# A change to a kernel

A Trainium2 kernel in Tile. Each change is traced through the code before it is run; then its result is given, and at the end why.

## The inputs

From the reference program:

~~~python
D_MODEL = 2048
BATCH = 1
SEQ = 256
DEPTH = 1
ATTN_HEADS = 8
HEAD_DIM = 128
ATTN_WIDTH = ATTN_HEADS * HEAD_DIM
CONV_WIDTH = D_MODEL // 2
CONV_K = 3
MOBA_BLOCK = 256
MOBA_TOP_K = 3
QUERY_CHUNK = 64
D_FF = 4 * D_MODEL
PLE_DIM = 256
RMS_EPS = 1e-6
IN_SIZES = (ATTN_WIDTH, ATTN_WIDTH, ATTN_WIDTH, CONV_WIDTH, CONV_WIDTH, CONV_WIDTH, D_MODEL, D_MODEL)
IN_COLS = sum(IN_SIZES)
kernel_name = 'hybrid_moba_shortconv_block'
_drawn_inputs = setup_inputs
def setup_inputs(seed: int = 0) -> dict:
    key = jax.random.key(seed)
    ks = jax.random.split(key, 16)
    f32 = jnp.float32
    def nrm(k, shape, scale):
        return jax.random.normal(k, shape, f32) * scale
    def gain(k, shape):
        return 1.0 + 0.05 * jax.random.normal(k, shape, f32)
    return {
        'x': nrm(ks[0], (BATCH, SEQ, D_MODEL), 1.0),
        'p': nrm(ks[1], (DEPTH, BATCH, SEQ, PLE_DIM), 1.0),
        'g_mix': gain(ks[2], (DEPTH, D_MODEL)),
        'w_in': nrm(ks[3], (DEPTH, D_MODEL, IN_COLS), D_MODEL ** -0.5),
        'g_q': gain(ks[4], (DEPTH, HEAD_DIM)),
        'g_k': gain(ks[5], (DEPTH, HEAD_DIM)),
        'w_conv': nrm(ks[6], (DEPTH, CONV_K, CONV_WIDTH), CONV_K ** -0.5),
        'w_attn_out': nrm(ks[7], (DEPTH, ATTN_WIDTH, D_MODEL), ATTN_WIDTH ** -0.5),
        'w_conv_out': nrm(ks[8], (DEPTH, CONV_WIDTH, D_MODEL), CONV_WIDTH ** -0.5),
        'w_o': nrm(ks[9], (DEPTH, D_MODEL, D_MODEL), D_MODEL ** -0.5),
        'g_mlp': gain(ks[10], (DEPTH, D_MODEL)),
        'w_up': nrm(ks[11], (DEPTH, D_MODEL, D_FF), D_MODEL ** -0.5),
        'w_down': nrm(ks[12], (DEPTH, D_FF, D_MODEL), D_FF ** -0.5),
        'g_ple': gain(ks[13], (DEPTH, D_MODEL)),
        'w_ple_gate': nrm(ks[14], (DEPTH, D_MODEL, D_MODEL), D_MODEL ** -0.5),
        'w_ple_proj': nrm(ks[15], (DEPTH, PLE_DIM, D_MODEL), PLE_DIM ** -0.5),
    }
def setup_inputs(seed=0):
    import zlib
    import numpy as np
    out = dict(_drawn_inputs(seed))
    spreads = {}
    factors = {'g_q': 8.0, 'g_k': 8.0, 'g_ple': 23.076}
    for name, (base, spread) in spreads.items():
        noise = np.random.default_rng([zlib.crc32(name.encode()), seed]).standard_normal(out[name].shape)
        drawn = base * np.exp(spread * noise) if base else spread * noise
        out[name] = __import__('jax').numpy.asarray(drawn.astype(out[name].dtype))
    for name, factor in factors.items():
        out[name] = (out[name] * factor).astype(out[name].dtype)
    return out
~~~

## The kernel

This version passes the check below. Parts that the changes do not touch are left out, as marked.

~~~python
from contextlib import ExitStack
import concourse.bass as bass
import concourse.tile as tile
from concourse import mybir
from concourse.masks import make_causal_mask, make_identity
from concourse._compat import with_exitstack
F32 = mybir.dt.float32
F32R = mybir.dt.float32r
BF16 = mybir.dt.bfloat16
AF = mybir.ActivationFunctionType
ALU = mybir.AluOpType
AX = mybir.AxisListType
PSUM = bass.MemoryType.PSUM
N_SLOT = 44
N_PART = 8
P = 128
S = 256
D = 2048
NT = S // P
HEADS = 8
HD = 128
CW = 512
KU = 4
UNIT = 2048
HALF = UNIT // 2
EPS = 1e-6
SCALE = HD ** -0.5
MASKED = -3.0e38
G_MIX, G_MLP, G_PLE, G_Q, G_K, W_CONV = 0, 16, 32, 48, 49, 50
N_VEC = W_CONV + 24
@with_exitstack
def hybrid_block_kernel(ctx: ExitStack, tc: tile.TileContext, ins: dict, out: bass.AP):
    nc = tc.nc
    const = ctx.enter_context(tc.tile_pool(name="const", bufs=1))
    wp = ctx.enter_context(tc.tile_pool(name="wp", bufs=N_PART))
    bp = ctx.enter_context(tc.tile_pool(name="bp", bufs=N_SLOT))
    sm = ctx.enter_context(tc.tile_pool(name="sm", bufs=2))
    pp = ctx.enter_context(tc.tile_pool(name="pp", bufs=1, space=PSUM))
    dram = ctx.enter_context(tc.tile_pool(name="dram", bufs=1, space=bass.MemoryType.DRAM))
    def slot(shape, dtype, name):
        return bp.tile(shape, dtype, tag="slot", name=name)
    banks = {"acc": [0, 1, 2, 3, 4, 5], "tr": [6, 7]}
    def psum(kind, shape, name):
        i = banks[kind].pop(0)
        banks[kind].append(i)
        return pp.tile(shape, F32, tag=f"b{i}", name=name)
    def bank(name):
        return psum("acc", [P, CW], name)
    ordered = [False]
    last_split = {}
    def behind(ins):
        prev = last_split[ins.ins.engine]
        order = mybir.DependencyInfo(mybir.DependencyClass.NoSync, mybir.DependencyReason.DATA)
        tc.add_manual_dep(ins.ins, prev, order, reason="behind")
    def inorder(ins):
        return tc.keep_in_program_order(ins) if ordered[0] else ins
    def act(*args, **kw):
        return inorder(nc.scalar.activation(*args, **kw))
    def mm(*args, **kw):
        return inorder(nc.tensor.matmul(*args, **kw))
    ordered_loads = [True]
    def load(*args):
        dma = nc.sync.dma_start(*args)
        return tc.keep_in_program_order(dma) if ordered[0] or ordered_loads[0] else dma
    class vec_ops:
        def __getattr__(self, name):
            return lambda *args, **kw: inorder(getattr(nc.vector, name)(*args, **kw))
    dve = vec_ops()
    vec = const.tile([P, N_VEC], F32, name="vec")
    nc.scalar.dma_start(vec, ins["vec"])
    zero = const.tile([P, CW], BF16, name="zero")
    dve.memset(zero, 0.0)
    idle = psum("tr", [P, CW], "idle")
    for _ in range(9):
        mm(idle, zero[:, :P], zero, start=True, stop=True)
    half = const.tile([P, 8], F32, name="half")
    dve.memset(half, -0.5)
    warm = const.tile([P, 8], F32, name="warm")
    act(warm, half, AF.Copy)
    ident = const.tile([P, P], F32, name="ident")
    make_identity(nc, ident)
    ones = const.tile([P, P], F32, name="ones")
# ... lines 83 to 87 left out
    def col(i):
        return vec[:, i:i + 1]
    def rsqrt_mean(dst, sumsq, n, k):
        dve.tensor_scalar(dst, sumsq, 1.0 / n, EPS, op0=ALU.mult, op1=ALU.add)
        nc.gpsimd.tensor_tensor(dst, dst, half[:, :k], op=ALU.pow)
    def high(hi, src):
        act(hi, src, AF.Copy)
    def low(lo, src, hi):
        dve.tensor_sub(lo, src, hi.bitcast(F32))
    def split(hi, lo, src, gain=None):
        if gain is None:
            pair = act(hi, src, AF.Copy), dve.tensor_sub(lo, src, hi.bitcast(F32))
            last_split.update((i.ins.engine, i.ins.name) for i in pair)
        else:
            act(hi, src, AF.Copy, scale=gain)
            dve.scalar_tensor_tensor(lo, src, gain, hi.bitcast(F32), op0=ALU.mult, op1=ALU.subtract)
    def xsplit(xs, k, src, gain=None, room=None):
        x = slot([P, 2, S], F32R, "x") if room is None else room
        split(x[:, 0, :], x[:, 1, :], src, gain)
        xs[k] = x
    pending = []
    def run_pending(n):
        for _ in range(min(n, len(pending))):
            pending.pop(0)()
    def split_half(raw, step=HALF, between=None):
        hi = wp.tile([P, HALF], F32R, tag="hi", name="w_hi")
        lo = wp.tile([P, HALF], F32R, tag="lo", name="w_lo")
        for i in range(0, HALF, step):
            if between:
                between(i // step)
            split(hi[:, i:i + step], lo[:, i:i + step], raw[:, i:i + step])
        return hi, lo
    def load_unit(w):
        raw = wp.tile([P, UNIT], F32, tag="raw", name="raw", bufs=4)
        load(raw, w)
        return [split_half(raw[:, h * HALF:(h + 1) * HALF]) for h in range(2)]
    def load_half(w):
        raw = wp.tile([P, HALF], F32, tag="raw", name="raw", bufs=4)
        load(raw, w)
        return split_half(raw)
    def load_rows(w):
        raw = wp.tile([P, UNIT], F32, tag="raw", name="raw", bufs=4)
        load(raw.rearrange("p (n f) -> p n f", n=4), w.rearrange("n p f -> p n f"))
        src = raw.rearrange("p (n k m) -> p k n m", n=4, k=KU)
        halves = []
        for h in range(2):
            hi = wp.tile([P, HALF], F32R, tag="hi", name="w_hi")
            lo = wp.tile([P, HALF], F32R, tag="lo", name="w_lo")
# ... lines 136 to 142 left out
        ps = [bank(f"ps_{name}_{t}") for t in range(NT)]
# ... lines 144 to 155 left out
    def qkv(c, loader=load_unit):
        return [lambda u=u: loader(ins["w_qkv"][c, u]) for u in range(4)]
    def tiles(wname, n, us=range(4)):
        w = ins[wname]
        return [lambda u=u: load_rows(w[n:n + 4, :, u * CW:(u + 1) * CW]) for u in us]
    def tile_of(wt, part, i):
        return wt[i // 8][part][:, (i % 8) * P:(i % 8 + 1) * P]
    def cols(wt, xs, name, at=0, nk=16, flush=None, ps=None):
        ps = bank(f"ps_{name}") if ps is None else ps
        def high(k):
            mm(ps, tile_of(wt, 0, at + k), xs[k].rearrange("p a s -> p (a s)"), start=k == 0, stop=k == nk - 1)
        for k in range(nk - 1):
            if k == flush:
                run_pending(len(pending))
            high(k)
        for k in range(nk):
            mm(ps[:, S:], tile_of(wt, 1, at + k), xs[k][:, 0, :], start=False, stop=False)
        high(nk - 1)
        return ps
    def summed(wt, xs, name, at=0, nk=16):
        ps = bank(f"ps_{name}")
        for k in range(nk):
            for part, i in ((0, 0), (0, 1), (1, 0)):
                mm(ps[:, :S], tile_of(wt, part, at + k), xs[k][:, i, :], start=(k, part, i) == (0, 0, 0), stop=k == nk - 1 and part == 1)
        return ps
    def total(dst, ps):
        act(dst, ps[:, S:], AF.Copy)
        dve.tensor_add(dst, ps[:, :S], dst)
    def temp(name):
        return sm.tile([P, S], F32, tag="temp", name=name, bufs=10)
    def square_sum(ss, i, src):
        if i == 0:
            act(ss, src, AF.Square)
        else:
            sq = slot([P, 2, S], F32, "sq")
            act(sq, src, AF.Square)
            dve.tensor_add(ss, ss, sq)
    def rstd_columns(ss, name, n=2):
        ps = psum("tr", [P, NT], f"ps_ss_{name}")
        for t in range(NT):
            for i in range(n):
                mm(ps[:, t:t + 1], ss[:, i, t * P:(t + 1) * P], ones[:, 0:1], start=i == 0, stop=i == n - 1)
        rstd = const.tile([P, NT], F32, name=f"rstd_{name}")
        rsqrt_mean(rstd, ps, D, NT)
        return rstd
    def one_part(ss):
        dve.tensor_add(ss[:, 0, :], ss[:, 0, :], ss[:, 1, :])
    def rstd_diag(rstd, name):
        diag = slot([P, NT, P], F32, f"diag_{name}")
        for t in range(NT):
            dve.tensor_scalar_mul(diag[:, t, :], ident, rstd[:, t:t + 1])
        return diag
    def rstd_rows(diag, name, tag="rstd_row"):
        ps = psum("tr", [P, S], f"ps_rstd_{name}")
        mm(ps, ones, diag.rearrange("p t s -> p (t s)"), start=True, stop=True)
        row = const.tile([P, S], F32, tag=tag, name=f"rstd_row_{name}")
        act(row, ps, AF.Copy)
        return row
    xT, st0, xraw = {}, {}, {}
    ss0 = slot([P, 2, S], F32, "ss0")
    def load_x(u, k=None):
        if u not in xraw:
            xraw[u] = slot([P, 2, S], F32, f"x_{u}")
        src = ins["xT"][u].rearrange("p (k s) -> p k s", s=S)
        if k is None:
            load(xraw[u], src)
        else:
            load(xraw[u][:, k, :], src[:, k, :])
    def first_chunks(chunks, names):
        ps = [[bank(f"ps_{name}_{t}") for t in range(NT)] for name in names]
        wt, raw = {}, {}
        ordered[0] = True
        def load_w(k, c):
            raw[k, c] = slot([P, CW], F32, "raw_first")
            load(raw[k, c], ins["w_qkv"][chunks[c], k // KU][:, k % KU * CW:(k % KU + 1) * CW])
        def product(c, k):
            hi, lo = (p[:, k % 2 * CW:(k % 2 + 1) * CW] for p in wt[c, k // 2])
            for i, w in ((0, hi), (0, lo), (1, hi)):
                for t in range(NT):
                    mm(ps[c][t], xT[k][:, i, t * P:(t + 1) * P], w, start=k == 0 and (i, w) == (0, hi), stop=k == 15 and i == 1)
        def parts(c, k):
            if k % 2 == 0:
                wt[c, k // 2] = tuple(wp.tile([P, HALF], F32R, tag=n, name=f"w_{n}") for n in ("hi", "lo"))
            return [p[:, k % 2 * CW:(k % 2 + 1) * CW] for p in wt[c, k // 2]]
        def load_k(k):
            if k == 0:
                load_w(0, 0)
                load_x(0, 0)
                load_w(0, 1)
                load_w(0, 2)
                load_x(0, 1)
            elif k < 16:
                for c in range(3):
                    load_w(k, c)
                if k % 2 == 1 and k < 15:
                    load_x(k // 2 + 1)
        for k in range(4):
            load_k(k)
        for k in range(16):
            load_k(k + 4)
            src, gain = xraw[k // 2][:, k % 2, :], col(G_MIX + k)
            x = xT[k] = slot([P, 2, S], F32R, "x")
            w = [parts(c, k) for c in range(3)]
            if k < 4:
                high(w[0][0], raw[k, 0])
# ... lines 261 to 284 left out
    def tokens(ps, name):
        parts = []
        for t in range(NT):
            raw = slot([P, CW], F32, f"{name}_{t}")
            act(raw, ps[t], AF.Copy, scale=st0["col"][:, t:t + 1])
            parts.append(raw)
        return parts
    def qk_evac(ps, name):
        parts = tokens(ps, name)
        ssq = sm.tile([P, NT, 4], F32, tag="ssqh", name=f"ssq_{name}")
        for t in range(NT):
            junk = sm.tile([P, HD], F32, tag="junk", name="junk", bufs=1)
            for h in range(4):
                act(junk, parts[t][:, h * HD:(h + 1) * HD], AF.Square, accum_out=ssq[:, t, h:h + 1])
        rinv = sm.tile([P, NT, 4, 1], F32, tag="rinvh", name=f"rinv_{name}")
        rsqrt_mean(rinv.rearrange("p t h o -> p (t h o)"), ssq.rearrange("p t h -> p (t h)"), HD, NT * 4)
        for t in range(NT):
            for h in range(4):
                x = parts[t][:, h * HD:(h + 1) * HD]
                dve.scalar_tensor_tensor(x, x, rinv[:, t, h, :], st0["gains"][:, name[0] == "k", :], op0=ALU.mult, op1=ALU.mult)
        rows_out = turned_room(f"turned_{name}")
        for t in range(NT):
            turn_out(rows_out[t * P:(t + 1) * P, :], parts[t])
        return rows_out
    def turn_out(dst, src, room=None):
        blocks = slot(src.shape, F32, "blocks") if room is None else room
        dve.transpose(blocks, src)
        nc.gpsimd.dma_start(dst, blocks if len(dst.shape) == 2 else blocks.rearrange("t (h c) -> t h c", c=S))
    def turn_in(dst, src):
        blocks = src.rearrange("(a i) (n b j) -> b i n a j", i=32, b=4, j=32)
        for b in range(4):
            nc.gpsimd.dma_start(dst[b * 32:(b + 1) * 32].rearrange("i n (a j) -> i n a j", j=32), blocks[b])
    def turned_room(name, tokens=S, columns=CW):
        return dram.tile([tokens, columns], F32, name=name)
    attnT, heads = {}, {}
    def head(h):
        c = h // 4
        o = (h % 4) * HD
        st = {}
        def fetch():
            st["qk"] = slot([P, 2, S], F32, f"qkT_{h}")
            for i, src in enumerate((qs[c], ks[c])):
                turn_in(st["qk"][:, i:i + 1, :], src[:, o:o + HD])
        def scores():
            if h % 4 < 3:
                heads[h + 1][0]()
            qk = st["qk"]
            ps = psum("tr", [P, 3, P], f"ps_s_{h}")
            mm(ps[:, 0, :], qk[:, 0, :P], qk[:, 1, :P], start=True, stop=True)
            mm(ps[:, 1:3, :], qk[:, 0, P:], qk[:, 1, :], start=True, stop=True)
            s = slot([P, 3, P], F32, f"s_{h}")
            dve.scalar_tensor_tensor(s, ps, SCALE, mask, op0=ALU.mult, op1=ALU.add)
            nmax = sm.tile([P, NT], F32, tag="nmax", name=f"nmax_{h}")
            den = sm.tile([P, NT], F32, tag="den", name=f"den_{h}")
            for t, part in enumerate((s[:, 0, :], s[:, 1:3, :].rearrange("p a b -> p (a b)"))):
                dve.tensor_reduce(nmax[:, t:t + 1], part, axis=AX.X, op=ALU.max, negate=True)
                act(part, part, AF.Exp, bias=nmax[:, t:t + 1], accum_out=den[:, t:t + 1])
            dve.reciprocal(den, den)
            dve.tensor_scalar_mul(s[:, 0, :], s[:, 0, :], den[:, 0:1])
            dve.tensor_scalar_mul(s[:, 1:3, :], s[:, 1:3, :], den[:, 1:2])
            out = turned_room(f"turned_p_{h}", P, 3 * P)
            turn_out(out, s.rearrange("p a b -> p (a b)"))
            st["pT"] = slot([P, 3, P], F32, f"pT_{h}")
            turn_in(st["pT"], out)
        def values():
            pT = st["pT"]
            ps = psum("tr", [P, S], f"ps_o_{h}")
            mm(ps, vs[c][0][:, o:o + HD], pT[:, 0:2, :], start=True, stop=False)
            mm(ps[:, P:], vs[c][1][:, o:o + HD], pT[:, 2, :], start=False, stop=True)
            xsplit(attnT, h, ps)
        heads[h] = fetch, scores, values
    for c in range(2):
# ... lines 357 to 368 left out
        heads[4 * c][0]()
        none = lambda: None
        if c == 0:
            pending.extend((none,) * 6 + (heads[0][1], none, none, none, heads[0][2], heads[1][1]))
            pending.extend((heads[2][1], none, none, heads[3][1], heads[1][2], none))
        else:
            for h in range(4, 8):
                pending.extend((heads[h][1], heads[h - 2][2], none))
            pending.extend((heads[6][2], lambda: conv(0), lambda: conv(1), heads[7][2], lambda: conv(2), lambda: conv(3)))
    convT, turned_c = {}, {}
    def conv(j):
        u, cb = (t[:, j % 2, :] for t in turned_c[j // 2])
        y = temp("y")
        behind(act(y, u, AF.Copy, scale=col(W_CONV + 16 + j)))
        for d, w in ((1, 8), (2, 0)):
            behind(dve.scalar_tensor_tensor(y[:, d:], u[:, :S - d], col(W_CONV + w + j), y[:, d:], op0=ALU.mult, op1=ALU.add))
        behind(dve.tensor_mul(y, y, cb))
        xsplit(convT, j, y)
    def turned_tiles(parts, name, room=None):
        out = dram.tile([2, S, S], F32, name=f"turned_{name}")
        for t in range(NT):
            turn_out(out[:, t * P:(t + 1) * P, :].rearrange("h t c -> t h c"), parts[t])
        halves = []
        for i in range(2):
            halves.append(slot([P, 2, S], F32, f"{name}_{i}") if room is None else room[:, 2 * i:2 * i + 2, :])
            turn_in(halves[i], out[i])
        return halves
    for q in range(2):
        u = tokens(rows(tiles("w_in", 8 + 4 * q), xT, f"cc_{q}"), f"u_{q}")
        ps = rows(tiles("w_in", 16 + 4 * q), xT, f"cx_{q}")
        for t in range(NT):
            dve.scalar_tensor_tensor(u[t], ps[t], st0["col"][:, t:t + 1], u[t], op0=ALU.mult, op1=ALU.mult)
        u = turned_tiles(u, f"uT_{q}", wp.tile([P, 4, S], F32, tag="t", name="uT", bufs=2))
        cb = tokens(rows(tiles("w_in", 4 * q), xT, f"cb_{q}"), f"cb_{q}")
        for i, pair in enumerate(zip(u, turned_tiles(cb, f"cbT_{q}"))):
            turned_c[2 * q + i] = pair
    pending.extend([none] * 10)
    for j in range(4, 8):
        pending.extend((lambda j=j: conv(j), none))
    def transposed(n, src, done):
        ps = psum("tr", [P, 2, S], f"tr_{n}")
        for i in range(2):
            o = (n + i) % 4 * P
            for t in range(NT):
                nc.tensor.transpose(ps[:, i, t * P:(t + 1) * P], src[t][:, o:o + P], ident)
        done(n, ps)
    mT, m_raw = {}, {}
    def split_m(n, src):
        room = wp.tile([P, 2, 2, S], F32R, tag="t", name="x_m", bufs=2) if n < 4 else None
        for i in range(2):
            xsplit(mT, n + i, src[i], room=None if room is None else room[:, i])
    def fetch_m(n, src):
        m_raw[n] = [temp(f"m_{n + i}") for i in range(2)]
        for i in range(2):
            o = (n + i) % 4 * P
            turn_in(m_raw[n][i].unsqueeze(1), src[:, o:o + P])
    for c in range(4):
        gates = []
        for i in range(2):
            ps = rows(tiles("w_in", 24 + 16 * i + 4 * c), xT, f"g{i}_{c}", pops=2)
            g = [slot([P, CW], F32, f"g{i}_{c}_{t}") for t in range(NT)]
            for t in range(NT):
                act(g[t], ps[t], AF.Sigmoid, scale=st0["col"][:, t:t + 1])
            gates.append(g)
        run_pending(len(pending))
        for i, xs in enumerate((attnT, convT)):
            ps = rows(tiles("w_branch", 4 * c, range(2 * i, 2 * i + 2)), xs, f"y{i}_{c}")
            for t in range(NT):
                dve.tensor_mul(gates[i][t], ps[t], gates[i][t])
        for t in range(NT):
            dve.tensor_add(gates[0][t], gates[0][t], gates[1][t])
        if c < 3:
            rows_out = turned_room(f"turned_m_{c}")
            for t in range(NT):
                turn_out(rows_out[t * P:(t + 1) * P, :], gates[0][t], gates[1][t])
            for n in (4 * c, 4 * c + 2):
                fetch_m(n, rows_out)
                pending.extend([lambda: None] * 3 + [lambda n=n: split_m(n, m_raw[n])])
        else:
            for n in (4 * c, 4 * c + 2):
                pending.append(lambda n=n, m=gates[0]: transposed(n, m, lambda n, ps: split_m(n, [ps[:, i, :] for i in range(2)])))
    r = {}
    def add_to_r(n, src):
        dst = r[n // 2][:, n % 2, :]
        for i in range(2):
            dve.tensor_add(dst, src[:, i * S:(i + 1) * S], dst)
    for u in range(8):
        r[u] = slot([P, 2, S], F32, f"r_{u}")
        load(r[u], ins["xT"][u].rearrange("p (k s) -> p k s", s=S))
    hT = {}
    ss1 = slot([P, 2, S], F32, "ss1")
    r_kept = [dram.tile([P, 2, S], F32, tag=f"r{u}", name=f"r_kept_{u}") for u in range(8)]
    for n in range(16):
        add_to_r(n, cols(load_unit(ins["w_o"][n]), mT, f"o_{n}", flush=12))
        xsplit(hT, n, r[n // 2][:, n % 2, :], col(G_MLP + n))
        if n % 2 == 1:
            square_sum(ss1, n // 2, r[n // 2])
            if n == 15:
                one_part(ss1)
            nc.gpsimd.dma_start(r_kept[n // 2], r[n // 2])
    LEAD = 6
    N_GROUP, GROUP = 6, 4
    N_BOTH = N_GROUP * GROUP
# ... lines 472 to 476 left out
    NU = len(units)
# ... lines 478 to 480 left out
    for i in range(N_GROUP):
        for side in ((0, 1), (1, 0))[i % 2]:
            items += [(side, j) for j in range(GROUP * i, GROUP * (i + 1))]
    items += [(0, j) for j in range(N_BOTH, 32)]
    first_of, last_of, seen, run = set(), set(), set(), []
    for a, b in zip([None] + items, items):
        if a is None or a[0] != b[0]:
            first_of.add(b)
            if a:
                last_of.add(a)
    FIRST = 5
    HALVED = {(0, 0), (0, 9)}
    staged = {g: [] for g in range(-2, NU + 4)}
    g = FIRST
    for a in items:
        assert g >= 2 * a[1] + 3
        for xs in ((0, 1), (2, 3)) if a in HALVED or a[1] >= N_BOTH else ((0, 1, 2, 3),):
            staged[g] = [(a, x) for x in xs]
            g += 1
    assert g == NU - 1
    def gate_part(n, wt, ks, first):
        ps = gates[n]
        def high_part(k):
            mm(ps, wt[0][:, k % 8 * P:(k % 8 + 1) * P], hP[k].rearrange("p a s -> p (a s)"), start=first and k == ks[0], stop=not first and k == ks[-1])
        last = 2 if first else 1
        for k in ks[:-last]:
            high_part(k)
        for k in ks:
            mm(ps[:, S:], wt[1][:, k % 8 * P:(k % 8 + 1) * P], hP[k][:, 0, :], start=False, stop=False)
        for k in ks[-last:]:
            high_part(k)
    def load_raw(g):
        if g < len(units) and g not in wU:
            kind, i = units[g]
            wU[g] = [wp.tile([P, UNIT], F32, tag="raw", name="raw", bufs=4)]
            if kind == "pg":
                for k, n in enumerate(i[:2]):
                    load(wU[g][0][:, k * HALF:(k + 1) * HALF], ins["w_ple_gate"][n][:, i[2] * HALF:(i[2] + 1) * HALF])
            else:
                load(wU[g][0], ins["w_up"][i] if kind == "up" else ins["w_down"][16 * i[0] + i[1]])
    def half_tiles(name):
        return tuple(wp.tile([P, HALF], F32R, tag=t, name=f"{name}_{t}") for t in ("hi", "lo"))
    def unit_half(g, h):
        if g >= len(units):
            return (lambda: None,) * 2
        raw = wU[g][0][:, h * HALF:(h + 1) * HALF]
        hi, lo = half_tiles("w")
        wU[g].append((hi, lo))
        return lambda: high(hi, raw), lambda: low(lo, raw, hi)
    LAST = len(items) - 8
    NATIVE = set(items[LAST:-4]) | {items[-1]}
    ADDED = {items[n] for n in range(GROUP, LAST) if (n - GROUP) % (2 * GROUP) in (0, 4, 6)} | set(items[LAST:])
    def pair_part(a, n, d):
        side, j = a
        n += 16 * (j // 8) + 8 * side
        k = 2 * (j % 8) + d
        return ins["w_down"][n:n + 4, :, k * P:(k + 1) * P].rearrange("n p m -> p n m")
    BLOCKS = ((0, 0), (4, 1), (4, 0), (0, 1))
    def load_pair(a):
        raw = wp.tile([P, 4, CW], F32, tag="raw", name="raw_s", bufs=4)
        wS[a]["raw"] = raw
        for i, block in enumerate(BLOCKS):
            if i != 2 or a not in ADDED:
                load(raw[:, i, :].rearrange("p (n m) -> p n m", n=4), pair_part(a, *block))
        if a in ADDED:
            nc.gpsimd.dma_start(wS[a]["t13"], raw[:, 0:2, :], accum_op=ALU.add)
    def load_added(a):
        wS[a] = {}
        if a in ADDED:
            t = wS[a]["t13"] = wp.tile([P, 2, CW], F32, tag="t", name="t13", bufs=2)
            for i in range(2):
                load(t[:, i, :].rearrange("p (n m) -> p n m", n=4), pair_part(a, *BLOCKS[2]))
    def sum_u(j):
        a11, a12, a21, a22 = (u_raw[2 * j + k][:, t * P:(t + 1) * P] for t in range(2) for k in range(2))
        s = slot([P, 4, P], F32, "s_raw")
        dve.tensor_sub(s[:, 0, :], a21, a22)
        dve.tensor_sub(s[:, 2, :], s[:, 0, :], a11)
        dve.tensor_sub(s[:, 1, :], a11, a21)
        dve.tensor_add(s[:, 3, :], a12, s[:, 2, :])
        return s
    def evacuated(ps, name, scale=None):
        st = slot([P, CW], F32, name)
        if scale is None:
            act(st, ps, AF.Copy)
        else:
            act(st, ps, AF.Copy, scale=scale)
        return st
    def keep(w, names, hi, lo):
        for i, name in enumerate(names):
            w[name] = hi[:, i * CW:(i + 1) * CW], lo[:, i * CW:(i + 1) * CW]
    def make(a, xs, evacuate, work):
        w, j = wS[a], a[1]
        raw = w["raw"]
        flat, halves = "p a f -> p (a f)", "p (a f) -> p a f"
        fresh = None
        if 0 in xs:
            if j not in sums:
                fresh = sum_u(j)
                sums[j] = tuple(slot([P, 4, P], F32R, f"s_{i}") for i in range(2))
            sh, sl = sums[j]
            for i, name in enumerate(("S1", "S3", "S2", "S4")):
                w[name] = sh[:, i, :], sl[:, i, :]
            if a in NATIVE:
                w["S1"], w["S3"] = fresh[:, 0, :], fresh[:, 1, :]
                fresh, sh, sl = (t[:, 2:, :] for t in (fresh, sh, sl))
            hi, lo = half_tiles("b")
            keep(w, ("B11", "B22"), hi, lo)
            src = raw[:, 0:2, :].rearrange(flat)
            high(hi, src)
            evacuate()
            if fresh is not None:
                high(sh, fresh)
            low(lo, src, hi)
            if a in ADDED:
                t13 = w["t13"]
            else:
                t13 = raw[:, 0:3:2, :]
                dve.tensor_add(t13, raw[:, 0:2, :], raw[:, 2:3, :].to_broadcast([P, 2, CW]))
            w["raw13"] = t13
        if 2 in xs:
            b21 = w["B21"] = tuple(slot([P, CW], F32R, f"b21_{n}") for n in range(2))
            high(b21[0], raw[:, 3, :])
            evacuate()
            out_turned()
            fill()
            dve.tensor_add(raw[:, 1, :], raw[:, 1, :], w["raw13"][:, 0, :])
            if 0 in xs:
                low(b21[1], raw[:, 3, :], b21[0])
                dve.tensor_add(raw[:, 3, :], raw[:, 1, :], raw[:, 3, :])
                raw24 = raw[:, 1:4:2, :]
            else:
                dve.tensor_add(raw[:, 2, :], raw[:, 1, :], raw[:, 3, :])
                low(b21[1], raw[:, 3, :], b21[0])
                raw24 = raw[:, 1:3, :]
                work()
        if 0 in xs:
            if fresh is not None:
                low(sl, fresh, sh)
            if 2 not in xs:
                work()
            out_turned()
            if a in NATIVE:
                w["T1"], w["T3"] = w["raw13"][:, 0, :], w["raw13"][:, 1, :]
                fill()
            else:
                t13 = half_tiles("t13")
                keep(w, ("T1", "T3"), *t13)
                view = [t.rearrange(halves, a=2) for t in t13]
                high(view[0], w["raw13"])
                fill()
                low(view[1], w["raw13"], view[0])
        if 2 in xs:
            t24 = half_tiles("t24")
            keep(w, ("T2", "T4"), *t24)
            view = [t.rearrange(halves, a=2) for t in t24]
            high(view[0], raw24)
            fill()
            low(view[1], raw24, view[0])
    PRODUCTS = ((("P1", "A11", "B11", 0, 3), ("P3", "S4", "B22", 0, 3)),
                (("P5", "S1", "T1", 0, 3), ("P7", "S3", "T3", 0, 2)),
                (("P7", "S3", "T3", 2, 3), ("P2", "A12", "B21", 0, 3)),
                (("P6", "S2", "T2", 0, 3), ("P4", "A22", "T4", 0, 3)))
    NAMES = ("P1", "P3", "P5", "P7", "P2", "P6", "P4")
    def products(a, x):
        j = a[1]
        for name, left, b, n0, n1 in PRODUCTS[x]:
            if a in first_of and n0 == 0:
                prod[name] = pp.tile([P, CW], F32, tag=f"b{int(name[1]) - 1}", name=name)
            if left[0] == "A":
                at = slice((int(left[1]) - 1) * P, int(left[1]) * P)
                k = 2 * j + int(left[2]) - 1
                xs = [uT[k][:, h, at] if k in uT else first_half(k)[:, h, :] for h in range(2)]
            else:
                xs = wS[a][left]
            if a in NATIVE and b in ("T1", "T3"):
                if n0 == 0:
                    mm(prod[name], xs, wS[a][b], start=a in first_of, stop=a in last_of or a == items[-1])
                continue
            for n in range(n0, n1):
                mm(prod[name], xs[n == 2], wS[a][b][n == 1], start=a in first_of and n == 0, stop=(a in last_of or a == items[-1]) and n == 2)
    parts = {(side, name): dram.tile([P, CW], F32, tag=f"part_{side}_{name}", name=f"part_{side}_{name}") for side in range(2) for name in NAMES}
    stored = set()
    def store(side, name):
        st = evacuated(prod[name], "part")
        how = {"accum_op": ALU.add} if (side, name) in stored else {}
        stored.add((side, name))
        nc.gpsimd.dma_start(parts[side, name], st, **how)
    def scaled(dst, src, by, other, how=ALU.add):
        dve.scalar_tensor_tensor(dst, src, by, other, op0=ALU.mult, op1=how)
    jobs, turns_due = [], []
    def fetch_part(side, h):
        tiles = {}
        for names in (("P2", "P4"), ("P3", "P5"), ("P1", "z"), ("P7", "P6")):
            t = slot([P, 2, S], F32, "part_in")
            for i, name in enumerate(names):
                tiles[name] = t[:, i, :]
                if name != "z":
                    load(tiles[name], parts[side, name][:, h * S:(h + 1) * S])
        p1, p2, p3, p4, p5, p6, p7, z = (tiles[n] for n in ("P1", "P2", "P3", "P4", "P5", "P6", "P7", "z"))
        def first():
            act(z, p1, AF.Copy, scale=up0)
            act(p1, p1, AF.Copy, scale=up1)
        jobs.extend((
            first,
            lambda: scaled(p7, p7, up1, p1),
            lambda: scaled(p2, p2, up0, z),
            lambda: scaled(p7, p6, up1, p7),
            lambda: scaled(z, p5, up0, z, ALU.subtract),
            lambda: scaled(p4, p4, up1, p7),
            lambda: (scaled(p3, p3, up0, z), turns_due.append((4 * side + h, (p2, p4)))),
            lambda: scaled(p5, p5, up1, p7, ALU.subtract),
            lambda: (scaled(p3, p6, down0, p3), turns_due.append((4 * side + 2 + h, (p3, p5)))),
        ))
    def turn_part(u, src):
        ps = bank("ps_part").rearrange("p (i s) -> p i s", i=2)
        for i in range(2):
            for t in range(NT):
                inorder(nc.tensor.transpose(ps[:, i, t * P:(t + 1) * P], src[t][:, i * P:(i + 1) * P], ident))
        def out():
            st = slot([P, 2, S], F32, "part_out")
            act(st, ps, AF.Copy)
            nc.gpsimd.dma_start(r_kept[u], st, accum_op=ALU.add)
        turned_out.append(out)
    filling, turned_out = [], []
    def out_turned():
        while turned_out:
            turned_out.pop(0)()
    def fill(n=1):
        for _ in range(min(n, len(filling))):
            filling.pop(0)()
    firsts = {}
    def first_half(k):
        return firsts[k // 4][:, k % 4 // 2]
    def up_sum(k, st):
        a = u_raw[k] = temp("a")
        dve.tensor_add(a, st[:, :S], st[:, S:])
    def up_parts(k):
        if k in uT:
            return uT[k], u_raw[k]
        return first_half(k), u_raw[k][:, :P]
    def up_high(k):
        act(u_raw[k], u_raw[k], AF.Relu)
        fill()
        act(u_raw[k], u_raw[k], AF.Square)
        fill()
        if k % 2 or k >= 2 * N_BOTH:
            uT[k] = slot([P, 2, S], F32R, "x")
        elif k % 4 == 0:
            firsts[k // 4] = slot([P, 2, 2, P], F32R, "x_first")
        x, src = up_parts(k)
        high(x[:, 0, :], src)
    def up_low(k):
        x, src = up_parts(k)
        low(x[:, 1, :], src, x[:, 0, :])
    def enter_high(n):
        hP[n] = slot([P, 2, S], F32R, "x")
        act(hP[n][:, 0, :], r[n // 2][:, n % 2, :], AF.Copy, scale=col(G_PLE + n))
    def enter_low(n):
        x = hP[n]
        dve.scalar_tensor_tensor(x[:, 1, :], r[n // 2][:, n % 2, :], col(G_PLE + n), x[:, 0, :].bitcast(F32), op0=ALU.mult, op1=ALU.subtract)
    squares = {}
    def square(u):
        squares[u] = slot([P, 2, S], F32, "sq") if squares else ss2
        act(squares[u], r[u], AF.Square)
    def add_square(u):
        if squares[u] is not ss2:
            dve.tensor_add(ss2, ss2, squares[u])
    def dn_done(q, n, st):
        y = temp("y_dn")
        dve.tensor_add(y, st[:, :S], st[:, S:])
        dve.tensor_mul(y, y, row1)
        to = r[n // 2][:, n % 2, :]
        if n < 12:
            nc.gpsimd.dma_start(to, y, accum_op=ALU.add)
        else:
            dve.tensor_add(to, to, y)
    def load_r(u):
        r[u] = slot([P, 2, S], F32, f"r_{u}")
        nc.gpsimd.dma_start(r[u], r_kept[u])
    fetching = {53: (1, 0), 56: (1, 1), 59: (0, 0), 62: (0, 1)}
    for g in range(2):
        load_raw(g)
        for h in range(2):
            for work in unit_half(g, h):
                work()
    load_raw(2)
    made = 4
    ended = None
    for g in range(NU):
        kind, i = units[g]
        ordered[0] = g > 1
        if g in (5, 7):
            banks["acc"] = [7, 5] if g == 5 else [7]
        reach = 1 if FIRST <= g < NU - 8 else 2
        for n in range(g + 2, g + reach + 2):
            load_raw(n)
        for a, x in staged[g + 1]:
            if x == 0:
                load_pair(a)
        for a, x in staged[g + 2]:
            if x == 0:
                load_added(a)
        if g in fetching:
            fetch_part(*fetching[g])
        for u in {NU - 8: (4, 5, 6, 7), NU - 4: (0, 1), NU - 3: (2, 3)}.get(g, ()):
            load_r(u)
        if g == NU - 3:
            ss2 = slot([P, 2, S], F32, "ss2")
        if g == NU - 2:
            praw = slot([P, 2, S], F32, "p")
            load(praw, ins["pT"].rearrange("p (k s) -> p k s", s=S))
        xs = hT if kind == "up" else {k: uT[16 * i[0] + k] for k in range(16)}
        ps = cols(wU[g][1:], xs, f"{kind}_{g}")
        ending = any(a in last_of for a, _ in staged[g - 1])
        carried = len(filling)
        if ending:
            assert not filling
            for a, x in staged[g - 1]:
                products(a, x)
        if g == 0:
            rstd1 = rstd_columns(ss1, "mlp", 1)
            scales = const.tile([P, 2 * NT], F32, name="scales")
            dve.tensor_mul(scales[:, :NT], rstd1, rstd1)
            dve.tensor_scalar_mul(scales[:, NT:], scales[:, :NT], -1.0)
            up0, up1, down0, down1 = (scales[:, t:t + 1] for t in range(2 * NT))
        if g == 1:
            row1 = rstd_rows(rstd_diag(scales, "mlp"), "mlp")
        done = [n for n in range(g) if n in evac] if g > 1 else []
        ups = [units[n][1] for n in done if units[n][0] == "up"]
        for k in ups:
            up_sum(k, evac.pop(done.pop(0)))
        halves = []
        while made < 2 * (g + reach) + 2 - (g == NU - 8):
            load_raw(made // 2)
            halves.append((made // 2, made % 2))
            made += 1
        for h in halves:
            on_act, on_dve = unit_half(*h)
            on_act()
            fill()
            on_dve()
        for k in ups:
            up_high(k)
        for k in ups:
            up_low(k)
        for n in done:
            dn_done(*units[n][1], evac.pop(n))
        taken = []
        queue = [] if ending else list(staged[g - 1])
        def take():
            if taken:
                return
            taken.append(evacuated(ps, kind))
            if ending:
                side = staged[g - 1][0][0][0]
                filling.extend(lambda name=name: store(side, name) for name in NAMES)
            if due and queue:
                products(*queue.pop(0))
                turn_part(*due.pop(0))
        due = [turns_due.pop(0)] if turns_due and queue else []
        def run_jobs():
            for _ in range(min(3, len(jobs))):
                jobs.pop(0)()
        fill(carried)
        if staged[g]:
            make(staged[g][0][0], [x for _, x in staged[g]], take, run_jobs)
        take()
        out_turned()
        if g == NU - 1:
            p1 = [evacuated(prod["P1"], "p1", by) for by in (up0, up1)]
            d, e = (slot([P, CW], F32, n) for n in "de")
            scaled(d, prod["P5"], up0, p1[0], ALU.subtract)
            scaled(e, prod["P3"], up0, d)
            f = slot([P, CW], F32, "f")
            scaled(f, prod["P7"], up1, p1[1])
        entering = {NU - 3: (8, 9), NU - 2: (10, 11, 12), NU - 1: (13, 14)}.get(g, ())
        for n in entering:
            enter_high(n)
            if n % 2 == 1:
                square(n // 2)
        for n in entering:
            enter_low(n)
        evac[g] = taken[0]
        if kind == "up" and i == 63:
            up_sum(i, evac.pop(g))
            up_high(i)
            up_low(i)
        for a, x in queue:
            products(a, x)
        assert not due
    assert not jobs and not turns_due
    half_of = {(n, h): (NU + n // 2 + (1 - h) * LEAD // 2, n % 2) for n in range(LEAD) for h in range(2)}
    def half_gate(n, h):
        g, i = half_of[n, h]
        if h == 1:
            gates[n] = bank(f"ps_pg_{n}")
        gate_part(n, wU[g][1 + i], range(8 * h, 8 * h + 8), h == 1)
    def prepare(n, h):
        g, i = half_of[n, h]
        if i == 0 and g not in wU:
            load_raw(g)
        return unit_half(g, i)
    def split_gate(n, h):
        for work in prepare(n, h):
            work()
    turned = {}
    def turn(n, m):
        transposed(n, m, lambda n, ps: turned.update({n // 2: ps}))
    def end_r(u):
        dve.tensor_add(r[u], turned[u], r[u])
        for n in (2 * u, 2 * u + 1):
            enter_high(n)
        square(u)
    def enter(u):
        for n in (2 * u, 2 * u + 1):
            enter_low(n)
    load_raw(NU + 3)
    banks["acc"], banks["tr"] = [7, 5, 1, 3, 4, 2], [0, 6]
    c11, u3, c12, c21, c22 = (slot([P, CW], F32, n) for n in ("c11", "u3", "c12", "c21", "c22"))
    scaled(c11, prod["P2"], up0, p1[0])
    scaled(u3, prod["P6"], up1, f)
    scaled(c21, prod["P4"], up1, u3)
    dn_done(3, 15, evac.pop(NU - 1))
    enter_high(15)
    square(7)
    enter_low(15)
    scaled(c12, prod["P6"], down0, e)
    scaled(c22, prod["P5"], up1, u3, ALU.subtract)
    half_gate(0, 1)
    low_part = {}
    def gate_high(n, h):
        do, low_part[n, h] = prepare(n, h)
        do()
# ... lines 914 to 916 left out
    for u in range(4):
        turn(*turns[u])
        end_r(u)
        gate_high(*weights[u + 1])
# ... lines 921 to 938 left out
    def finish(n, gate, proj):
# ... lines 940 to 943 left out
        else:
            dve.tensor_mul(y, gate[:, :S], row2)
        act(y, y, AF.Sigmoid)
        if n < 15:
            z = temp(f"proj_{n}")
# ... lines 949 to 955 left out
        dve.tensor_add(y, y, r[n // 2][:, n % 2, :])
        load(out[n * P:(n + 1) * P, :], y)
    ready, projs = [], {}
    for n in range(16):
        if n == 0:
            wproj = load_half(ins["w_ple_proj"][0])
            for m in range(4):
                projs[m] = evacuated(cols([wproj], pT, f"proj_{m}", at=2 * m, nk=2, ps=psum("tr", [P, CW], f"ps_proj_{m}")), "proj")
        elif n % 4 == 0:
            wproj = load_half(ins["w_ple_proj"][n // 4])
# ... lines 966 to 975 left out
        else:
            proj = (cols if n < 15 else summed)([wproj], pT, f"proj_{n}", at=2 * (n % 4), nk=2)
        ready.append((n, gate, proj))
        if n == 0:
            continue
# ... lines 981 to 985 left out
def _chunks(w):
    import numpy as _np
    k, n = w.shape
    w = w.reshape(k // (KU * P), KU, P, n // CW, CW).transpose(3, 0, 2, 1, 4)
    return _np.ascontiguousarray(w).reshape(n // CW, k // (KU * P), P, UNIT)
def _tiles(w):
    import numpy as _np
    k, n = w.shape
    w = w.reshape(k // D, 16, P, n // P, P).transpose(0, 3, 2, 1, 4)
    return _np.ascontiguousarray(w).reshape(-1, P, UNIT)
def kernel(**inputs):
# ... lines 997 to 999 left out
    a = {k: _np.asarray(v) for k, v in inputs.items()}
    def pairs(v):
        t = v.T.reshape(-1, 2, P, S).transpose(0, 2, 1, 3)
        return _np.ascontiguousarray(t).reshape(-1, P, 2 * S)
    lay = {"xT": pairs(a["x"][0]), "pT": pairs(a["p"][0, 0])[0]}
    rows = [a[k][0].reshape(-1, P) for k in ("g_mix", "g_mlp", "g_ple", "g_q", "g_k", "w_conv")]
    lay["vec"] = _np.ascontiguousarray(_np.concatenate(rows, axis=0).T)
# ... lines 1007 to 1015 left out
    ins = {
        k: nc.dram_tensor(f"in_{k}_dram", v.shape, mybir.dt.from_np(v.dtype), kind="ExternalInput").ap()
        for k, v in lay.items()
    }
    out = nc.dram_tensor("out_dram", (D, S), F32, kind="ExternalOutput").ap()
# ... lines 1021 to 1025 left out
~~~

## The check

Each version is built for the chip and then run in the instruction-level simulator with its race detector on. The run must end, and the outputs must be finite and agree with the reference within bounds. A version can fail by a data race, a semaphore race, a deadlock, NaN or inf, wrong values, a read of memory that it has not written, or a refusal by the build. The simulator fills memory that was never written with NaN and refuses most reads of bytes that still belong to an earlier tile. Tile gives a tile its slot at its first write; tiles of one tag take their slots in the order in which the code first writes them, while other ready work may be reordered; a deadlock over slots is found when the kernel is built.

## Change 1, to the kernel above

~~~diff
--- before.py
+++ after.py
@@ -601,7 +601,6 @@
             b21 = w["B21"] = tuple(slot([P, CW], F32R, f"b21_{n}") for n in range(2))
             high(b21[0], raw[:, 3, :])
             evacuate()
-            out_turned()
             fill()
             dve.tensor_add(raw[:, 1, :], raw[:, 1, :], w["raw13"][:, 0, :])
             if 0 in xs:
@@ -618,7 +617,6 @@
                 low(sl, fresh, sh)
             if 2 not in xs:
                 work()
-            out_turned()
             if a in NATIVE:
                 w["T1"], w["T3"] = w["raw13"][:, 0, :], w["raw13"][:, 1, :]
                 fill()
@@ -667,19 +665,36 @@
         nc.gpsimd.dma_start(parts[side, name], st, **how)
     def scaled(dst, src, by, other, how=ALU.add):
         dve.scalar_tensor_tensor(dst, src, by, other, op0=ALU.mult, op1=how)
-    jobs, turns_due = [], []
-    def fetch_part(side, h):
+    jobs, later = [], {}
+    def add_parts(side):
         tiles = {}
-        for names in (("P2", "P4"), ("P3", "P5"), ("P1", "z"), ("P7", "P6")):
-            t = slot([P, 2, S], F32, "part_in")
-            for i, name in enumerate(names):
-                tiles[name] = t[:, i, :]
-                if name != "z":
-                    load(tiles[name], parts[side, name][:, h * S:(h + 1) * S])
-        p1, p2, p3, p4, p5, p6, p7, z = (tiles[n] for n in ("P1", "P2", "P3", "P4", "P5", "P6", "P7", "z"))
+        for name in ("P1", "P7", "P2", "P6", "P5", "P4", "P3"):
+            tiles[name] = slot([P, CW], F32, "part_in")
+            load(tiles[name], parts[side, name])
+        p1, p2, p3, p4, p5, p6, p7 = (tiles[f"P{i}"] for i in range(1, 8))
+        z = slot([P, CW], F32, "part_in")
         def first():
             act(z, p1, AF.Copy, scale=up0)
             act(p1, p1, AF.Copy, scale=up1)
+        def turn(i, pair):
+            room = turned_room(f"turned_s_{side}_{i}")
+            blocks = [slot([P, CW], F32, "blocks") for _ in range(NT)]
+            for t in range(NT):
+                dve.transpose(blocks[t], pair[t])
+            def out():
+                for t in range(NT):
+                    nc.gpsimd.dma_start(room[t * P:(t + 1) * P, :], blocks[t])
+            def back():
+                st = []
+                for k in range(2):
+                    st.append(slot([P, 2, S], F32, "part_out"))
+                    turn_in(st[k], room[:, k * S:(k + 1) * S])
+                def add():
+                    for k in range(2):
+                        nc.gpsimd.dma_start(r_kept[4 * side + 2 * i + k], st[k], accum_op=ALU.add)
+                later.setdefault(step[0] + 1, []).append(add)
+            later.setdefault(step[0] + 1, []).append(out)
+            later.setdefault(step[0] + 2, []).append(back)
         jobs.extend((
             first,
             lambda: scaled(p7, p7, up1, p1),
@@ -687,24 +702,13 @@
             lambda: scaled(p7, p6, up1, p7),
             lambda: scaled(z, p5, up0, z, ALU.subtract),
             lambda: scaled(p4, p4, up1, p7),
-            lambda: (scaled(p3, p3, up0, z), turns_due.append((4 * side + h, (p2, p4)))),
+            lambda: turn(0, (p2, p4)),
+            lambda: scaled(p3, p3, up0, z),
             lambda: scaled(p5, p5, up1, p7, ALU.subtract),
-            lambda: (scaled(p3, p6, down0, p3), turns_due.append((4 * side + 2 + h, (p3, p5)))),
+            lambda: scaled(p3, p6, down0, p3),
+            lambda: turn(1, (p3, p5)),
         ))
-    def turn_part(u, src):
-        ps = bank("ps_part").rearrange("p (i s) -> p i s", i=2)
-        for i in range(2):
-            for t in range(NT):
-                inorder(nc.tensor.transpose(ps[:, i, t * P:(t + 1) * P], src[t][:, i * P:(i + 1) * P], ident))
-        def out():
-            st = slot([P, 2, S], F32, "part_out")
-            act(st, ps, AF.Copy)
-            nc.gpsimd.dma_start(r_kept[u], st, accum_op=ALU.add)
-        turned_out.append(out)
-    filling, turned_out = [], []
-    def out_turned():
-        while turned_out:
-            turned_out.pop(0)()
+    filling, step = [], [0]
     def fill(n=1):
         for _ in range(min(n, len(filling))):
             filling.pop(0)()
@@ -757,7 +761,7 @@
     def load_r(u):
         r[u] = slot([P, 2, S], F32, f"r_{u}")
         nc.gpsimd.dma_start(r[u], r_kept[u])
-    fetching = {53: (1, 0), 56: (1, 1), 59: (0, 0), 62: (0, 1)}
+    adding = {53: 1, 58: 0}
     for g in range(2):
         load_raw(g)
         for h in range(2):
@@ -780,8 +784,11 @@
         for a, x in staged[g + 2]:
             if x == 0:
                 load_added(a)
-        if g in fetching:
-            fetch_part(*fetching[g])
+        step[0] = g
+        for work in later.pop(g, ()):
+            work()
+        if g in adding:
+            add_parts(adding[g])
         for u in {NU - 8: (4, 5, 6, 7), NU - 4: (0, 1), NU - 3: (2, 3)}.get(g, ()):
             load_r(u)
         if g == NU - 3:
@@ -826,7 +833,6 @@
         for n in done:
             dn_done(*units[n][1], evac.pop(n))
         taken = []
-        queue = [] if ending else list(staged[g - 1])
         def take():
             if taken:
                 return
@@ -834,18 +840,13 @@
             if ending:
                 side = staged[g - 1][0][0][0]
                 filling.extend(lambda name=name: store(side, name) for name in NAMES)
-            if due and queue:
-                products(*queue.pop(0))
-                turn_part(*due.pop(0))
-        due = [turns_due.pop(0)] if turns_due and queue else []
         def run_jobs():
-            for _ in range(min(3, len(jobs))):
+            for _ in range(min(2, len(jobs))):
                 jobs.pop(0)()
         fill(carried)
         if staged[g]:
             make(staged[g][0][0], [x for _, x in staged[g]], take, run_jobs)
         take()
-        out_turned()
         if g == NU - 1:
             p1 = [evacuated(prod["P1"], "p1", by) for by in (up0, up1)]
             d, e = (slot([P, CW], F32, n) for n in "de")
@@ -865,10 +866,10 @@
             up_sum(i, evac.pop(g))
             up_high(i)
             up_low(i)
-        for a, x in queue:
-            products(a, x)
-        assert not due
-    assert not jobs and not turns_due
+        if not ending:
+            for a, x in staged[g - 1]:
+                products(a, x)
+    assert not jobs and not later
     half_of = {(n, h): (NU + n // 2 + (1 - h) * LEAD // 2, n % 2) for n in range(LEAD) for h in range(2)}
     def half_gate(n, h):
         g, i = half_of[n, h]
~~~

### Trace

**Step 1. The hunks, in order.**
- `make`: both `out_turned()` calls go. They wrote `part_out` slots from PSUM.
- `fetch_part(side, h)` becomes `add_parts(side)`: seven `[P, CW]` loads, one slot each, plus `z`. It uses tag `slot` (`N_SLOT = 44`, 2048 bytes each).
- New `turn`: DVE transposes into two `blocks` slots, DRAM rooms `turned_s_{side}_{i}`, two `part_out` slots, accumulation into `r_kept[4 * side + 2 * i + k]`.
- Job list: 11 jobs instead of 9. `turn_part`, its PSUM bank and `turned_out` go.
- `fetching` becomes `adding = {53: 1, 58: 0}`. `later` is popped at each `g`.
- `queue` and `due` go; products come at the end of the step; `run_jobs` takes 2 instead of 3.

**Step 2. Positions of the steps.** `items` has 6·8 + 8 = 56 entries. `HALVED` adds 2 steps and the last eight items add 8, so 66 steps run from 5 and `g == NU - 1` gives NU = 72. Item (0,24) is staged at 5 + 48 + 2 = 55 and 56, (0,25) at 57 and 58, (0,26) at 59 and 60. The `units` lines are left out, but 64 ups plus 8 `dn` units (q = 3, `dn_done(3, 15, ...)`) give 72. A `dn` unit reads `uT[16 * i[0] + k]`, that is uT[48..63], so it can only follow the ups, at 64..71.

**Step 3. Are the parts stored before they are fetched?** Side 1's last item (1,23) is staged at 50, and its products come at 51 as `ending`. The seven stores drain through `fill` at 51 and 52. `add_parts(1)` comes at 53. Side 0's last stored run ends with (0,19), staged at 42, well before 58. Both reads follow their writes.

**Step 4. Job timing.** `work()` runs only for halved items, so from 55 on. Two per step give side 1 jobs 1-2 at 55, 3-4 at 56, 5-6 at 57, 7-8 at 58, 9-10 at 59 and 11 at 60. All 22 end at 65. Side 1 adds land at 61 and 63, before `load_r(4..7)` at 64. Side 0 adds land at 66 and 68; `load_r` comes at 68 for u = 0, 1 and at 69 for 2, 3. `later` is empty by 69, so the assertion holds.

**Step 5. Are the values right?** `turn(0, (p2, p4))` covers 512 columns. `room[:, k * S:(k + 1) * S]` goes to r_kept[4·side + k], as h did. Pair (p3, p5) goes to 4·side + 2 + k, also as before. With room[32a+i, 128n+32b+j] = orig[32a+j, 128n+32b+i], `turn_in` puts orig[token 32a+j, feature 128n+32b+i] at partition 32b+i, plane n, column 32a+j. That is the wanted layout. The arithmetic jobs keep their order. `dve.transpose` is SBUF to SBUF in 32×32 blocks, which the Trainium skill's "VectorE: DVE Perf Modes" gives as its form.

**Step 6. PSUM.** From g = 7 `banks["acc"] = [7]`, so dropping `ps_part` changes no rotation. P1..P7 hold b0..b6. At g = 71, `evacuated(prod["P1"], ...)` and the reads of P5, P3 and P7 come before products x = 2, 3. The last item is `NATIVE`, so its P7 third with n0 = 2 is skipped by `continue`; nothing is missed.

**Step 7. Do 44 slots hold everything at g = 58?** Live before the step's own loads:
- hT: 16 slots, read by every up unit until g = 63.
- uT[48..56]: 9 slots. Products alone would release them, but the `dn` units read them from 64 on, so none frees.
- (0,25) made at 57: `s_raw` plus two sums, 3 slots (NATIVE is (0,24)..(0,27) and the last).
- evac[57]: 1.
- side 1: after jobs 1-6 only p1 is dead. p2, p3, p4, p5, p6, p7 and z remain, 7 slots.

That is 36. `add_parts(0)` loads seven more: 43. Its z is first written at 60, so it does not count yet.

**Step 8. The rest of g = 58.** `up_sum` frees evac[57] (42). `up_high(57)` takes uT[57] (43). In `make`, `high(b21[0], raw[:, 3, :])` takes one (44). `evacuate()` needs another. PE can finish `cols(58)` and then products of staged[57], which release `s_raw` (its S1 and S3 are read at x = 1). That gives 43, and the evacuation makes 44. Next on DVE in the `else` branch:

`low(b21[1], raw[:, 3, :], b21[0])`

This needs a 45th slot. The live ones are hT 16, uT[48..57] 10, sums 2, b21[0] 1, evac[58] 1, side 1 7, side 0 7 = 44.

**Step 9. Can anything release one?** evac[58] is freed by `up_sum` of step 59, behind this DVE instruction under `keep_in_program_order`. Side 1's tiles are freed by jobs 7 onward, called by `work()`, which follows this `low` on DVE. Side 0's tiles wait for later jobs still. The sums and b21[0] wait for products of staged[58], which need b21[1]. hT waits for up units to 63, and each needs bank 7 evacuated by a later step; the evacuation of 59 also needs a slot. uT waits for 64. Side 0's loads cannot give way, since tiles of one tag are first written in code order and the loads come first. The cycle closes.

**Step 10. Does the same count fit the passing code?** Before the change, the fullest stretch is 62 and 63: h = 0 and h = 1 of side 0 hold 4 + 4 slots, hT 16, and uT grows to 16. At 63 after the products of staged[62]: 16 + 15 + 8 + s_raw and sums 3 + evac 1 = 43, then uT[63] makes 44, with `s_raw` released by `low(sl, ...)`. It fits barely. The old version held at most 8 part tiles; the new one holds 14 at 58.

**Step 11. Other places.** At g = 53: hT 16, uT 43, 45, 47 and 48..51, `firsts` 2, sums 6, b21 2, evac 1 = 34, plus 7 = 41. Products at the step's end free what the step needs, so 53 passes. At 60, two `part_out` slots join side 0's seven and uT[48..59], again near 44. The first block remains at 58.

**Step 12. Forecast.** Data placement, timing against `load_r` and PSUM all close. The slot count at g = 58 exceeds 44 by one, with every holder behind the waiting DVE instruction. The margin is small and `units` is unseen, but its length and order follow from printed lines. The forecast is a deadlock over `slot`, found when the kernel is built.

Verdict before the run: it deadlocks (chance of passing: 12 in 100).

### Result

The version deadlocked.

~~~text
DeadlockException: Deadlock detected!
Tile b21_1_11330 (needed by I-11336, InstTensorTensor from kernel.py::67) is waiting for a slot of tag 'slot' of pool 'bp' (bufs=44); all of that tag's slots are held by b21_0_11329, part_in_10811, part_in_10813, part_in_10815, part_in_10817, part_in_10819, part_in_10821, part_in_10823, part_in_11266, part_in_11268, part_in_11270, part_in_11272, part_in_11274, part_in_11276, part_in_11278, s_0_11238, s_1_11239, up_11332, x_10419, x_10524, x_10651, x_10747, x_10869, x_10966, x_11061, x_11155, x_11230, x_11326, x_4789, x_4837, x_4887, x_4935, x_4987, x_5035, x_5087, x_5135, x_5187, x_5235, x_528 [cut]
Tile raw_11436 (needed by I-11437, InstDMACopy from kernel.py::63) is waiting for a slot of tag 'raw' (without tag= or offset=, a tile's tag is its name) of pool 'wp' (bufs=4); all of that tag's slots are held by raw_11259, raw_11355, raw_s_11105, raw_s_11261.
If the tiles on a line above must be live at the same time, raise bufs= for their tag or give some of them another tag.
  line 1022, in kernel: with tile.TileContext(nc) as tc:
~~~

## Trying a fix

Steps 8 and 9 found it: `b21_1_11330` is the 45th tile, needed by the DVE subtraction, while fourteen `part_in` tiles are held; the holder list is cut. Loading side 0 at 58 sets it off. Its fetch must follow side 1's last job at 60; the `raw` line is likely downstream.

~~~diff
--- before.py
+++ after.py
@@ -762,5 +762,5 @@
         r[u] = slot([P, 2, S], F32, f"r_{u}")
         nc.gpsimd.dma_start(r[u], r_kept[u])
-    adding = {53: 1, 58: 0}
+    adding = {53: 1, 61: 0}
     for g in range(2):
         load_raw(g)
~~~

Side 1's tiles are out of the jobs by 60, so 58 peaks near 40. The fullest step becomes 62: hT 16, uT 14, side 0 seven, two `part_out`, sums two, b21 two, evacuation one, exactly 44, and the `part_out` pair can drain independently. Side 0's turns move to 64 and 66, its adds to 67 and 69; `later` runs before `load_r(2)` and `load_r(3)` at 69. The thin slot margin is the main risk. Chance of passing: 82 in 100.

The patched version was refused by the build.

~~~text
ValueError: Unable to balance aps with more than 3 dims for APs part_out_11428 and turned_s_1_0_11322 with shapes [32, 16, 1, 32] and [32, 2, 8, 32]; aps [[512, 32], [32, 16], [1, 1], [1, 32]] and [[512, 32], [128, 2], [16384, 8], [1, 32]]
  Generated at kernel.py:316
  line 1022, in kernel: with tile.TileContext(nc) as tc:
~~~

### A second try, on top of the first

The `b21_1` deadlock is no longer reported; the build now refuses a DMA that it hid, though this does not prove every later slot fits. `turn_in` builds (i, n, a, j). For `room[:, k * S:(k + 1) * S]` in a room 512 wide, the source steps are 512, 128, 16384 and 1 over 32, 2, 8 and 32. No neighbours merge, so four dims remain against a limit of three. Change 1's `turn_in(st[k], room[:, k * S:(k + 1) * S])` set it off. `turned_tiles` escapes because its source rows are 256 wide: i steps 256, n steps 128 twice, and they merge; `pT` merges likewise with 384. A repair must remove one dim. `fetch` and `fetch_m` already read 512-wide rooms one 128-column plane at a time, leaving i, a, j. The same form here leaves the room and its writes alone.

~~~diff
--- before.py
+++ after.py
@@ -689,5 +689,6 @@
                 for k in range(2):
                     st.append(slot([P, 2, S], F32, "part_out"))
-                    turn_in(st[k], room[:, k * S:(k + 1) * S])
+                    for n in range(2):
+                        turn_in(st[k][:, n:n + 1, :], room[:, k * S + n * P:k * S + (n + 1) * P])
                 def add():
                     for k in range(2):
~~~

Each transfer now has the shape that `fetch` uses: 32 partitions, one plane, 8 blocks of 32 columns, three dims. The two planes take features 0 to 127 and 128 to 255 of the same quarter, so values keep their places. DMAs double in number, but the slots and their first-write order stay. The remaining risk is the count of 44 at step 62, or a timing-dependent order that this refusal still hid. Chance of passing: 82 in 100.

The patched version passed the check.

The run confirms both hunks together: the delayed fetch and the plane-wise read cure the shortage and the four-dim transfer, though not on a chip. Given up are side 0's early fetch and slack: its last adds now share step 69 with `load_r`. "must follow side 1's last job" was not shown; no run tried 60. "DMAs double" holds for the read-backs alone, four to eight per `st[k]`. Planes at `k` = 1 take room columns 256 to 511.

## Why change 1 failed

The deciding rule is in the message and in `N_SLOT = 44`: a tile gets no slot while all of its tag's slots are held. Before the change, each fetch loaded half the columns, two parts to a tile, so it held four slots and not seven at once.

The second refusal states the other rule: the two sides of a DMA must balance within three dims. That neighbours that step evenly merge first is inferred from the message, where the planes and blocks of `part_out` stand as one dim of 16, and from the calls on rooms 256 and 384 wide that build. The old `turn_part` never met it, since it turned through PSUM with `nc.tensor.transpose` and read no DRAM room back.

On a chip. The build stops while the instructions are being ordered, so no program exists and nothing reaches a chip.

The trace in hindsight. Steps 7 to 9 decided it and hold. Two counts are false, both in step 10. At 63 the products of `staged[62]` follow `cols` of step 63 on the ordered tensor engine, and by the order of units in step 2 that `cols` is the last reader of `hT`, so the 16 `hT` slots do not belong in a count taken after those products. The old version also held up to nine part tiles in code order, not eight: at 59 and at 62 the last pair of the fetch before, (p3, p5), was turned only in `take()`, after that step's `fetch_part` had loaded four more beside the four in work. The forecast rested on neither. The `units` table in step 2 is left out, and the order of ups then `dn` units was inferred.

Step 5 checked where the values go and not whether the build can express the transfer: `turn_in` of two planes from a 512-wide room was refused once the fetch had moved. The patched version keeps that layout, read one plane at a time, and its values passed. Step 11's fear about step 60 was not tested as written, since the patched version no longer holds side 0's seven tiles there.

To carry over. When a change fetches data in fewer, larger batches from a shared slot pool, count the live slots at the step where the next batch's loads meet the unfinished jobs of the last one, including tiles that wait behind the blocked instruction on its ordered engine. When it also reuses a DMA helper on a wider room, write out the steps of both sides and count the dims left after merging.
